# A change to a kernel

A Trainium2 kernel in raw Bass. Each change is traced through the code before it is run; then its result is given, and at the end why.

## The inputs

From the reference program:

~~~python
D_MODEL = 1024
BATCH = 1
SEQ = 256
DEPTH = 2
GRID_W = 64
CTX_LEN = 256
EPS = 1e-6
N_HEADS = 8
HEAD_DIM = 64
V_DIM = 2 * HEAD_DIM
QK_W = N_HEADS * 2 * HEAD_DIM
ATTN_W = N_HEADS * V_DIM
ROPE_HALF = HEAD_DIM // 2
ROPE_BASE = 10000.0
Q_BLOCK = 128
POOL_SIZES = (2, 4, 8, 16)
N_POOL_GROUPS = 4
POOL_W = D_MODEL
POOL_G = POOL_W // N_POOL_GROUPS
CONV_W = D_MODEL
CONV_K = 3
N_BRANCH = 3
N_MOD = 6
N_KEYS = 128
N_EXPERTS = N_KEYS * N_KEYS
PEER_HEADS = 8
PEER_TOPK = 16
PEER_QDIM = 256
PEER_HALF = PEER_QDIM // 2
PEER_CHUNK = 128
Q_OFF = 0
K_OFF = Q_OFF + QK_W
V_OFF = K_OFF + QK_W
POOL_OFF = V_OFF + ATTN_W
CIN_OFF = POOL_OFF + POOL_W
CB_OFF = CIN_OFF + CONV_W
CC_OFF = CB_OFF + CONV_W
GATE_OFF = CC_OFF + CONV_W
IN_W = GATE_OFF + N_BRANCH * D_MODEL
PLE_DIM = 256
MIX_WIDTH = D_MODEL
RET_HEAD_DIM = 128
RET_HEADS = (MIX_WIDTH // 2) // RET_HEAD_DIM
RET_WIDTH = RET_HEADS * RET_HEAD_DIM
MOBA_HEAD_DIM = 128
MOBA_WIDTH = MOBA_HEADS * MOBA_HEAD_DIM
def setup_inputs(seed=0):
    out = dict(first_inputs(seed))
    for name, value in second_inputs(seed + 1).items():
        if name != "x":
            out[name + "_2"] = value
    return out
def setup_inputs(seed=0):
    import zlib
    import numpy as np
    out = dict(_drawn_inputs(seed))
    spreads = {}
    factors = {'q_norm_g': 5.734,
     'k_norm_g': 5.631,
     'lam_vecs': 2.861,
     'attn_norm_g': 4.069,
     'pool_scale': 3.441,
     'norm_g_2': 2.954,
     'ret_norm_g_2': 6.261,
     'q_norm_g_2': 8.0,
     'k_norm_g_2': 8.0,
     'ple_norm_g_2': 15.82}
    for name, (base, spread) in spreads.items():
        noise = np.random.default_rng([zlib.crc32(name.encode()), seed]).standard_normal(out[name].shape)
        drawn = base * np.exp(spread * noise) if base else spread * noise
        out[name] = __import__('jax').numpy.asarray(drawn.astype(out[name].dtype))
    for name, factor in factors.items():
        out[name] = (out[name] * factor).astype(out[name].dtype)
    return out
~~~

## The kernel

This version passes the check below. Parts that the changes do not touch are left out, as marked.

~~~python
import itertools
import math
from contextlib import ExitStack
import numpy as np
import concourse.bass as bass
from concourse import mybir
F32 = mybir.dt.float32
U32 = mybir.dt.uint32
ALU = mybir.AluOpType
ACT = mybir.ActivationFunctionType
AX_X = mybir.AxisListType.X
P = 128
BANK = 512
D = 1024
KC = D // P
SEQ = 256
NT = 2
N_HEADS, HEAD_DIM = 8, 64
GRID_W = 64
EPS = 1e-6
POOL_SIZES = (2, 4, 8, 16)
K_OFF, V_OFF, POOL_OFF, CIN_OFF, GATE_OFF = 1024, 2048, 3072, 4096, 7168
N_EXPERTS, N_KEYS = 16384, 128
PEER_HEADS, TOPK = 8, 16
# ... lines 25 to 34 stand in the diff
N_BUCKETS, MAX_DISTANCE = 32, 2048
ROOT = math.sqrt(2.0 / math.pi)
class Counts:
# ... lines 38 to 42 left out
    def at(self, key):
# ... lines 44 to 47 left out
    def inc(self, ins, *key):
        self.n += self.step
        ins.then_inc(self.sem, self.step)
        if key:
            self.counts.put(key, self.n)
        return self.n
class Lane:
# ... lines 55 to 58 left out
    def beside(self):
        return Lane(self.name, self.e, self.ops, self.passed)
    def inc(self, ins, *key):
        self.last = self.ops.inc(ins, *key)
    def until(self, signal, value):
        if self.passed.get(signal, 0) < value:
            self.e.wait_ge(signal.sem, value)
            self.passed[signal] = value
    def wait_ge(self, of, *key):
        signal = of.ops if isinstance(of, Lane) else of
        self.until(signal, signal.counts.at(key))
# ... lines 70 to 74 left out
    def mark(self, *key):
        self.ops.counts.put(key, max(self.ops.n, 1))
def alone(program):
    for _ in program:
        pass
def together(main, sides):
    def items():
        for first, last, program in sides:
            for share in program:
                yield first + (last - first) * share
    side = items()
    due = next(side, None)
    for slot in main:
        while due is not None and due <= slot:
            due = next(side, None)
    while due is not None:
        due = next(side, None)
class Kernel:
    def __init__(self, nc, ctx, counts, dram):
        self.nc, self.d, self.counts = nc, dram, counts
        def signal(name, step):
            return Signal(ctx.enter_context(nc.semaphore(name)), counts, step)
# ... lines 97 to 100 left out
        self.sp = Lane("sp", nc.sync, signal("sp_ops", 1))
# ... lines 102 to 111 left out
        self.band_in = signal("band_landed", 16)
        self.keys_in = signal("keys_landed", 16)
        self.first_q_in = signal("first_query_weights_landed", 16)
        self.ahead_in = signal("ahead_landed", 16)
        self.tables_in = signal("tables_landed", 16)
        self.p_in = signal("p_landed", 16)
        self.stored = signal("stored", 16)
        self.mods_out = [signal(f"mods_stored{g}", 16) for g in range(3)]
# ... lines 120 to 126 stand in the diff
        self.slots = {call: {row: slot for row, (slot, _) in zip(self.peer_order(), plan)} for call, plan in self.plan_of.items()}
        def sb(name, *shape, dt=F32):
            return ctx.enter_context(nc.sbuf_tensor(name, [P, *shape], dt))
        self.h = sb("h", 4, D)
        self.xT = sb("xT", KC, BANK)
        self.w = [sb(f"w{s}", KC * BANK) for s in range(2)]
        self.big = sb("big", 4, 4 * D)
        self.merged = sb("merged", 4, D)
        self.bb = sb("bb", 16 * 256)
        self.bc = sb("bc", 6, D)
# ... lines 137 to 139 left out
        self.ident = sb("ident", P)
        self.rope = sb("rope", 2, 4, 32)
        self.small = sb("small", 640)
# ... lines 143 to 145 left out
        self.ps = ctx.enter_context(nc.psum_tensor("ps", [P, 8, BANK], F32))
# ... lines 147 to 149 left out
        self.mcol = self.small[:, 320:384]
# ... lines 151 to 156 left out
    def after(self, lane, stage):
        for e in self.engines:
            lane.wait_ge(e, "end", stage, e.name)
# ... lines 160 to 168 left out
    def load_row(self, sp, i, row, *key, dst=None):
        n = row.shape[-1]
        dst = self.bc[:, i, 0:n] if dst is None else dst
        self.row_in[i].inc(sp.e.dma_start(dst, row.broadcast_to((P, n))), "row", *key)
    def linear_load(self, sp, name, c, source, kc=KC, last=0):
        self.load_w(sp, c % 2, [(self.wk(c % 2, kc), source(c))], (name, "mm", c, last), name, c)
    def linear_sp(self, sp, name, chunks, source, kc=KC, last=0):
# ... lines 176 to 193 left out
    def transposed_pe(self, pe, name, src, n_tiles, banks=8, ready=None):
        for tile in range(n_tiles):
            if ready:
                ready(tile)
            for half in range(2):
                i = 2 * tile + half
                if i >= banks:
                    pe.wait_ge(self.act, name, "turned", i - banks)
# ... lines 202 to 205 left out
    def transposed_act(self, act, name, n_tiles, dst, banks=8):
# ... lines 207 to 216 left out
    def norm_act(self, act, name, tiles):
        junk = self.tmp[:, 0:2, :].rearrange("p a b -> p (a b)")
        for i, tile in enumerate(tiles):
            act.inc(act.x.activation(junk, self.h[:, tile, :], ACT.Square, accum_out=self.small[:, 8 + i:9 + i]))
        act.mark(name, "squares")
    def norm_pool(self, pool, name, n, col=8):
        s = self.small[:, col:col + n]
        pool.wait_ge(self.dve, name, "mean")
        pool.inc(pool.e.tensor_tensor(s, s, self.minus_half.broadcast_to((P, n)), ALU.pow), name, "rstd")
    def norm_dve(self, dve, name, tiles, dst, slots, modulated):
        n = len(tiles)
        gain = None
        if slots is not None:
            gain, shift = self.bc[:, slots[0], :], self.bc[:, slots[2], :]
            dve.wait_ge(self.row_in[slots[0]], "row", name, 0)
        if modulated:
            dve.wait_ge(self.row_in[slots[1]], "row", name, 1)
            dve.wait_ge(self.row_in[slots[2]], "row", name, 2)
            dve.inc(dve.x.scalar_tensor_tensor(out=gain, in0=self.bc[:, slots[1], :], scalar=1.0, in1=gain, op0=ALU.add, op1=ALU.mult))
        s = self.small[:, 8:8 + n]
        dve.wait_ge(self.act, name, "squares")
        dve.inc(dve.x.tensor_scalar(s, s, 1.0 / D, EPS, ALU.mult, ALU.add), name, "mean")
        dve.wait_ge(self.pool, name, "rstd")
        for i, tile in enumerate(tiles):
            rstd = self.small[:, 8 + i:9 + i]
# ... lines 242 to 252 left out
        for n, (row, dst) in enumerate(zip(rows, self.expert_rows())):
            self.load_row(sp, 3 + n, row, name, n, dst=dst)
    def expert_gain_dve(self, dve, name):
        gain, scale, _ = self.expert_rows()
        for i in range(3):
            dve.wait_ge(self.row_in[3 + i], "row", name, i)
        dve.inc(dve.x.scalar_tensor_tensor(out=gain, in0=scale, scalar=1.0, in1=gain, op0=ALU.add, op1=ALU.mult))
    def expert_norm_act(self, act, l, tile):
        act.wait_ge(self.dve, f"mix{l}", "added", tile)
        act.inc(act.x.activation(self.merged[:, tile, :], self.h[:, tile, :], ACT.Square, accum_out=self.small[:, 8 + tile:9 + tile]), f"norm2{l}0", "squares", tile)
    def expert_norm_pool(self, pool, name, tile):
        s = self.small[:, 8 + tile:9 + tile]
        pool.wait_ge(self.dve, name, "mean", tile)
        pool.inc(pool.e.tensor_tensor(s, s, self.minus_half, ALU.pow), name, "rstd", tile)
    def expert_norm_dve(self, dve, name, tile):
        s, out = self.small[:, 8 + tile:9 + tile], self.merged[:, tile, :]
        gain, _, shift = self.expert_rows()
        dve.wait_ge(self.act, name, "squares", tile)
        dve.inc(dve.x.tensor_scalar(s, s, 1.0 / D, EPS, ALU.mult, ALU.add), name, "mean", tile)
        dve.wait_ge(self.pool, name, "rstd", tile)
        dve.inc(dve.x.scalar_tensor_tensor(out=out, in0=self.h[:, tile, :], scalar=s, in1=gain, op0=ALU.mult, op1=ALU.mult))
        dve.inc(dve.x.tensor_tensor(out, out, shift, ALU.add), name, "normed", tile)
# ... lines 275 to 309 left out
        cT, slot, bank = self.small[:, 32:48], self.mod_slot[n], 6 + n % 2
# ... lines 311 to 327 left out
        ins = pe.e.matmul(self.ps[:, 6 + n % 2, P:P + 8], self.mrow[0:98, self.mod_place(n)], picked, start=True, stop=True)
        pe.inc(ins, "mod turned", n)
    def mod_out_act(self, act, n):
        l, c, at = n // 12, n % 12, self.mod_place(n)
# ... lines 332 to 346 left out
        first = 32 * (n // 12) + 8 * (n % 12)
        act.wait_ge(self.pe, "mod turned", n)
        act.inc(act.e.copy(self.mcol[:, first:first + 8], self.ps[:, 6 + n % 2, P:P + 8]), "mod column", n)
    def mod_columns_dve(self, dve, l):
        scale = self.mcol[:, 32 * l + 16:32 * l + 32].rearrange("p (k s) -> p k s", s=2)
        gain = self.small[:, 416 + 8 * l:424 + 8 * l].unsqueeze(2).broadcast_to((P, KC, 2))
        dve.wait_ge(self.bmod_in, "b_mod")
        dve.wait_ge(self.act, "mod column", 12 * l + 3)
        dve.inc(dve.x.scalar_tensor_tensor(out=scale, in0=scale, scalar=1.0, in1=gain, op0=ALU.add, op1=ALU.mult), "mod gain", l)
    def rstd_dve(self, dve, name, tiles, dst):
        n = len(tiles)
        s = self.small[:, 8:8 + n]
        dve.wait_ge(self.act, name, "squares")
        dve.inc(dve.x.tensor_scalar(s, s, 1.0 / D, EPS, ALU.mult, ALU.add), name, "mean")
        dve.wait_ge(self.pool, name, "rstd")
        for i, tile in enumerate(tiles):
            dve.inc(dve.x.tensor_scalar(dst(i), self.h[:, tile, :], self.small[:, 8 + i:9 + i], None, ALU.mult), name, "scaled", i)
# ... lines 364 to 395 left out
        dve.inc(dve.x.tensor_scalar(s, s, 1.0 / D, EPS, ALU.mult, ALU.add), name, "mean")
        dve.wait_ge(self.pool, name, "rstd")
        for tile in (2 * stream, 2 * stream + 1):
            dve.inc(dve.x.tensor_scalar(self.ba(tile), self.h[:, tile, :], self.small[:, 8 + tile:9 + tile], None, ALU.mult), name, "scaled", tile)
# ... lines 400 to 405 left out
                pe.wait_ge(self.dve, f"norm0{stream}", "scaled", tile)
# ... lines 407 to 426 left out
            pe.wait_ge(self.first_lane(k), f"norm0{tile // 2}", "modulated", k)
            return self.lhs(k, tile)
        return lhs
    def modulated_ready(self, pe, name):
        pe.wait_ge(self.act, name, "modulated", "act")
        pe.wait_ge(self.dve, name, "modulated", "dve")
# ... lines 433 to 497 left out
    def project_act(self, act, name, tiles, first, chunks, flip=0, beside=None):
# ... lines 499 to 558 left out
    def gated_sp(self, sp, l, branch, product, beside=None):
# ... lines 560 to 577 left out
    def gated_pe(self, pe, l, branch, tiles, product, beside=None):
# ... lines 579 to 613 left out
    def gated_act(self, act, l, branch, tiles, product, beside=None):
# ... lines 615 to 625 left out
    def gated_dve(self, dve, l, branch, tiles, product, first, scale_row=None, beside=None):
# ... lines 627 to 711 left out
        def scores(n):
            s, q = units[n % nu]
            pe.wait_ge(self.act, *key, "turned", n // nu, s, 1)
            if n >= 4:
                pe.wait_ge(self.act, *key, "o", n - 4)
            qkT = self.att_lane(s)
            for i in range(2):
                half = slice(64 * i, 64 * i + 64)
                ins = pe.e.matmul(self.ps[:, self.att_bank(n) + i, :], qkT[half, 0, q * P:(q + 1) * P], qkT[half, 1, :], start=True, stop=True)
            pe.inc(ins, *key, "scores", n)
# ... lines 722 to 752 left out
        scale = HEAD_DIM ** -0.5
# ... lines 754 to 792 left out
        bank = lambda n: 2 * ((n + 2) % 4)
        scale = HEAD_DIM ** -0.5
# ... lines 795 to 837 left out
            dve.inc(dve.x.tensor_scalar(ss, ss, 1.0 / P, EPS, ALU.mult, ALU.add), "att norm", l, tile, "mean")
            dve.wait_ge(self.pool, "att norm", l, tile, "rstd")
# ... lines 840 to 844 left out
            pool.wait_ge(self.dve, "att norm", l, tile, "mean")
            pool.inc(pool.e.tensor_tensor(ss, ss, self.minus_half.broadcast_to((P, 8)), ALU.pow), "att norm", l, tile, "rstd")
# ... lines 847 to 850 left out
        act.inc(act.x.activation(junk, self.h[:, tile, :], ACT.Square, accum_out=self.small[:, 8 + tile:9 + tile]), name, "squares", tile)
    def tile_mean_dve(self, dve, name, tile):
        s = self.small[:, 8 + tile:9 + tile]
        dve.wait_ge(self.act, name, "squares", tile)
        dve.inc(dve.x.tensor_scalar(s, s, 1.0 / D, EPS, ALU.mult, ALU.add), name, "mean", tile)
    def tile_rstd_pool(self, pool, name, tile):
        s = self.small[:, 8 + tile:9 + tile]
        pool.wait_ge(self.dve, name, "mean", tile)
        pool.inc(pool.e.tensor_tensor(s, s, self.minus_half, ALU.pow), name, "rstd", tile)
    def tile_normed_dve(self, dve, name, tile, gain=None):
        s, out, h = self.small[:, 8 + tile:9 + tile], self.merged[:, tile, :], self.h[:, tile, :]
        dve.wait_ge(self.pool, name, "rstd", tile)
# ... lines 863 to 866 left out
        dve.inc(ins, name, "normed", tile)
    def tile_turn_pe(self, pe, name, tile):
        for half in range(2):
# ... lines 870 to 872 left out
            pe.inc(ins, name, "turn", 2 * tile + half)
    def tile_turned_act(self, act, name, tile):
        for half in range(2):
            act.wait_ge(self.pe, name, "turn", 2 * tile + half)
            act.inc(act.e.copy(self.xT[:, 4 * half:4 * half + 4, tile * P:(tile + 1) * P],
                               self.ps[:, 4 + 2 * tile + half, :].rearrange("p (k t) -> p k t", k=4)), name, "turned", 2 * tile + half)
# ... lines 879 to 963 left out
        for half in range(2):
# ... lines 965 to 967 left out
            pe.inc(ins, f"mT{l}", "turn", 2 * tile + half)
# ... lines 969 to 971 left out
        pe.wait_ge(self.act, f"mT{l}", "turned", 2 * tile + 1)
# ... lines 973 to 984 left out
                pe.inc(ins, name, "gate", c, tile)
# ... lines 986 to 1033 left out
        for half in range(2):
            act.wait_ge(self.pe, f"mT{l}", "turn", 2 * tile + half)
            act.inc(act.e.copy(self.mixT()[:, 4 * half:4 * half + 4, tile * P:(tile + 1) * P],
                               self.ps[:, 4 + 2 * tile + half, :].rearrange("p (k t) -> p k t", k=4)), f"mT{l}", "turned", 2 * tile + half)
# ... lines 1038 to 1233 left out
    def layer1_dve(self, dve):
# ... lines 1235 to 1253 left out
        dve.wait_ge(self.row_in[3], "row", "pool scale", 1)
        for c in range(2):
            self.gate1_dve(dve, 2 + c)
            sg, scale = self.gate_rows(c), self.pool_scale1()[:, c * BANK:(c + 1) * BANK]
# ... lines 1258 to 1278 left out
    def aheadT(self):
        return self.merged[:, 0:2, :].rearrange("p a b -> p (a b)").rearrange("p (k t) -> p k t", k=KC)
    def ahead_w(self):
        return self.wk(0), self.w[1][:, 0:3 * D].rearrange("p (k g n) -> p k g n", k=KC, g=3)
    def ahead_prep_sp(self, sp):
        sp.wait_ge(self.pe, "peer00", "scores", STEPS - 1)
        rows = [self.d["norm2_g"][0:1, :], self.mod_row(0, 1, 3)(1), self.mod_row(0, 1, 3)(0)]
        for i, row in enumerate(rows):
            self.load_row(sp, 1 + i, row, "norm201", i, dst=self.bb[:, i * D:(i + 1) * D])
        sp.wait_ge(self.dve, "ctx", "conv", "all")
# ... lines 1289 to 1316 stand in the diff
    def ahead_sp(self, sp):
# ... lines 1318 to 1329 left out
    def ahead_gate_pe(self, pe):
        xT = self.aheadT()
# ... lines 1332 to 1359 left out
    def ahead_pe(self, pe):
        xT, place = self.aheadT(), self.ahead_place()
        proj_w, conv_w = self.ahead_w()
        for turn in range(KC):
            yield self.ahead_at(turn, 0)
            pe.wait_ge(self.w_in[0], "w", "ahead proj", turn)
            if turn:
                pe.wait_ge(self.dve, "ahead", "convolved", turn - 1)
            else:
                self.modulated_ready(pe, "norm10")
                pe.wait_ge(self.act, "peer01", "q out", 15)
            for i in range(2):
                for k in range(KC):
                    yield self.ahead_at(turn, (8 * i + k) / 40)
                    ins = pe.e.matmul(self.ps[:, 6 + i, :], xT[:, k, i * P:(i + 1) * P], proj_w[:, k, :], start=k == 0, stop=k == KC - 1)
                pe.inc(ins, "ahead", "proj", turn, i)
            pe.wait_ge(self.w_in[1], "w", "ahead conv", turn)
            for n, g in enumerate((2, 0, 1)):
                if n == 1:
                    pe.wait_ge(self.act, "ahead", "copied", turn)
                for k in range(KC):
                    if not k % 2:
                        yield self.ahead_at(turn, (16 + 6 * n + 0.75 * k) / 40)
                    ins = pe.e.matmul(place[g], conv_w[:, k, g, :], xT[:, k, :], start=k == 0, stop=k == KC - 1)
                pe.inc(ins, "ahead", "conv", turn, g)
        yield from self.ahead_gate_pe(pe)
# ... lines 1386 to 1427 left out
    def side_plan(self, name, stages, first, last):
        total = sum(time for _, time, _ in stages)
        plan, at, n = {"emptied": []}, first, 0
        for stage, time, by in stages:
# ... lines 1432 to 1434 left out
            at, n = at + length, n + len(by)
        self.plans[name] = plan
    def slot(self, name, stage, share, lag=0):
        at, length, _ = self.plans[name][stage]
# ... lines 1439 to 1653 left out
    def ctx_pe(self, pe):
        name, v = "ctx", self.ctx_views()
        lhs = lambda k, i: v["xT"][:, k, i * P:(i + 1) * P]
        yield self.slot(name, "q", 0)
        pe.wait_ge(self.act, "ctx xT")
        yield from self.side_linear_pe(pe, name, "q", 2, lhs)
        yield from self.ctx_att_pe(pe)
        yield from self.side_gated_pe(pe, name, "gate0", None, lhs, None)
        yield from self.side_conv_pe(pe, name, "conv", lambda k: v["xT"][:, k, :])
        yield from self.side_gated_pe(pe, name, "gate2", "conv", lhs, v["convT"], (self.dve, name, "conv", "all"))
        yield from self.side_linear_pe(pe, name, "pool", 2, lhs)
        yield self.slot(name, "band", 0)
        pe.wait_ge(self.act, name, "pooled in")
        pe.wait_ge(self.band_in, "ctx band")
        yield from self.side_band_pe(pe, name, "band", v["pooled_in"], v["band"])
        yield from self.side_gated_pe(pe, name, "gate1", "pool", lhs, v["convT"], (self.act, name, "pooled"))
        for n in range(4):
            yield self.slot(name, "turn", n / 4)
            if n == 0:
                pe.wait_ge(self.dve, name, "gate1", "merged", 1, 1)
            bank = self.side_take(pe, name, "turn", n)
            for j in range(4):
                c = 4 * (n % 2) + j
                ins = pe.e.transpose(self.ps[:, bank, j * P:(j + 1) * P], v["merged"][n // 2][:, c * P:(c + 1) * P], self.ident[:, :])
            pe.inc(ins, name, "turn", n)
        yield self.slot(name, "mix", 0)
        pe.wait_ge(self.act, name, "mT")
        yield from self.side_linear_pe(pe, name, "mix", 2, lhs)
# ... lines 1682 to 1783 left out
    def ctx_att_pe(self, pe):
        name, v = "ctx", self.ctx_views()
        cols = lambda head: slice(head * P, (head + 1) * P)
        def turn_qk(head):
            if head == 0:
                pe.wait_ge(self.dve, name, "q normed")
            bank = self.side_take(pe, name, "att", 3 * head)
# ... lines 1791 to 1794 left out
        def scores(u):
            head, i = u // 2, u % 2
            bank = self.side_take(pe, name, "att", 3 * head + 1 + i)
            pe.wait_ge(self.act, name, "qk turned", head)
            qkT = v["qkT"][head % 2]
            for a in range(2):
                half = slice(64 * a, 64 * a + 64)
                if a:
                    pe.wait_ge(pe, name, "half", u)
                ins = pe.e.matmul(self.ps[:, bank, a * SEQ:(a + 1) * SEQ], qkT[half, i * P:(i + 1) * P], qkT[half, SEQ:2 * SEQ], start=True, stop=True)
                pe.inc(ins, name, "scores" if a else "half", u)
        def turn(u):
            bank = self.side_bank(name, "att", 3 * (u // 2) + 1 + u % 2)
# ... lines 1808 to 1811 left out
        def output(u):
            bank = self.side_bank(name, "att", 3 * (u // 2) + 1 + u % 2)
# ... lines 1814 to 1829 left out
    def ctx_att_act(self, act):
        name, v = "ctx", self.ctx_views()
        bank = lambda u: self.side_bank(name, "att", 3 * (u // 2) + 1 + u % 2)
# ... lines 1833 to 1863 left out
    def ctx_att_dve(self, dve):
        name, v = "ctx", self.ctx_views()
        lam = self.small[:, 80:84]
        for u in range(16):
            i = u % 2
            m, e, bank = v["m"][i], v["e"][i], self.side_bank(name, "att", 3 * (u // 2) + 1 + i)
            yield self.ctx_unit_slot(u, 1)
            dve.wait_ge(self.pe, name, "scores", u)
# ... lines 1872 to 1887 left out
        for n in range(4):
            yield self.slot(name, "gate0", 0.3, 4)
            dve.wait_ge(self.pool, name, "o rstd")
            dve.inc(dve.x.tensor_tensor(o(n), o(n), ss[:, 4 * n:4 * n + 4].unsqueeze(2).broadcast_to((P, 4, P)), ALU.mult))
            dve.inc(dve.x.tensor_tensor(o(n), o(n), v["att_gain"].unsqueeze(1).broadcast_to((P, 4, P)), ALU.mult))
    def peer_views(self):
# ... lines 1894 to 1897 left out
        v = dict(cand=flat[:, 0:256], cand2=flat[:, 256:512], hot=flat[:, 512:1024].rearrange("p (i k j) -> p i k j", i=2, k=TOPK),
# ... lines 1899 to 1906 left out
                 xT=self.tmp2[:, :, :].rearrange("p a b -> p (a b)").rearrange("p (k t) -> p k t", k=KC),
# ... lines 1908 to 1910 left out
    def peer_order(self):
        order = [("u", e) for e in range(PART)]
        for part in range(PARTS):
            for i in range(0, PART, 2):
                order += [("v", PART * part + i), ("v", PART * part + i + 1)]
                if part + 1 < PARTS:
# ... lines 1917 to 1943 stand in the diff
        both = [(i, 0, 2) for i in range(4, 16)]
        return [(i, 0, 1) for i in range(4)] + both[:2] + [(i, 1, 2) for i in range(4)] + both[2:]
    def ahead_of(self, stream, step):
        if step:
# ... lines 1948 to 1954 stand in the diff
        return max(n for n, (i, t0, t1) in enumerate(self.query_items(stream)) if i in chosen and t0 <= tile < t1)
    def pairs(self, part):
        return slice(part % 4 * PART, part % 4 * PART + PART)
    def peer_sp(self, sp, l, stream, row):
        name = f"peer{l}{stream}"
        for c in range(4):
            last = self.last_query(stream, range(4 * c, 4 * c + 4), 1)
# ... lines 1962 to 1973 stand in the diff
                self.load_row(sp, n + 1, self.d["norm_g_2"][n:n + 1, :], f"norm2nd{n}", 0, dst=self.gain2(n))
    def token_bank(self, half):
        return (0, 1, 5, 6)[half]
    def peer_pe(self, pe, l, stream):
        name, p = f"peer{l}{stream}", self.peer_views()
        ring = self.slots[l, stream]
        items = self.query_items(stream)
        def tokens_turned(tile):
# ... lines 1982 to 1986 left out
            pe.wait_ge(self.act, f"{name} xT", "turned", 2 * tile + 1)
        def query(n):
            i, t0, t1 = items[n]
            c, g = i // 4, i % 4
            if stream or n > 1:
                pe.wait_ge(self.w_in[c % 2], "w", name, c)
                w = self.wk(c % 2)
            else:
                pe.wait_ge(self.first_q_in, "first wq", l)
                w = self.first_w()
            if n >= 3:
                pe.wait_ge(self.act, name, "q out", n - 3)
            for k in range(KC):
                ins = pe.e.matmul(self.ps[:, 5 + n % 3, t0 * P:t1 * P], w[:, k, g * P:(g + 1) * P], p["xT"][:, k, t0 * P:t1 * P],
                                  start=k == 0, stop=k == KC - 1)
            pe.inc(ins, name, "q", n)
        def scores(step):
            tile, head = step // PEER_HEADS, step % PEER_HEADS
            pe.wait_ge(self.act, name, "q out", self.last_query(stream, (2 * head, 2 * head + 1), tile))
            pe.wait_ge(self.keys_in, f"peer{l}0", "keys")
            if step:
                pe.wait_ge(self.dve, name, "ranked", step - 1)
            if step >= 3 and step % 2:
                pe.wait_ge(self.dve, name, "eidxT", step // 2 - 1)
            elif step >= 4:
                pe.wait_ge(self.dve, name, "diag", step // 2 - 2)
            for i in range(2):
                g = 2 * head + i
                ins = pe.e.matmul(p["score"][:, i * P:(i + 1) * P], p["qT"][:, tile, g, :], p["keys"][:, g * P:(g + 1) * P], start=True, stop=True)
            pe.inc(ins, name, "scores", step)
        def turn(src, dst):
            for j in range(4):
                ins = pe.e.matmul(dst[32 * j:32 * j + 32, :], src, self.ident[:, j:P:4], start=True, stop=True)
# ... lines 2020 to 2025 left out
        def turn_weights(part):
# ... lines 2027 to 2032 stand in the diff
                for j in range(4):
                    first = (4 * (half % 2) + j) * P
# ... lines 2035 to 2052 stand in the diff
            for n in range(2, 4):
                query(n)
            scores(1)
            pe.wait_ge(self.dve, f"norm2{l}0", "normed", 1)
            tokens_turned(1)
        paced = self.query_order(stream)
        for at, (kind, e) in enumerate(self.peer_order()):
            yield at
            part, n = e // PART, e % PART
# ... lines 2062 to 2067 stand in the diff
                    scores(step + 2)
                if k == at_turn and step % 2 == 0:
# ... lines 2070 to 2072 left out
                turn_weights(part)
            if n == 1:
# ... lines 2075 to 2080 stand in the diff
                    for j in range(2):
                        if not half:
                            pe.wait_ge(self.gathered[slots[j]], name, "v", e - 1 + j)
# ... lines 2084 to 2090 left out
    def peer_act(self, act, l, stream):
        name, p = f"peer{l}{stream}", self.peer_views()
        def tokens_turned(tile):
            for half in range(2):
                act.wait_ge(self.pe, f"{name} xT", "turn", 2 * tile + half)
                act.inc(act.e.copy(p["xT"][:, 4 * half:4 * half + 4, tile * P:(tile + 1) * P],
                                   self.ps[:, (2 if tile else 4) + half, :].rearrange("p (k t) -> p k t", k=4)), f"{name} xT", "turned", 2 * tile + half)
        def query(n):
            i, t0, t1 = self.query_items(stream)[n]
            act.wait_ge(self.pe, name, "q", n)
            act.inc(act.e.copy(p["qT"][:, t0:t1, i, :], self.ps[:, 5 + n % 3, t0 * P:t1 * P].rearrange("p (t n) -> p t n", n=P)), name, "q out", n)
        if stream:
            for half in range(4):
                act.wait_ge(self.pe, f"{name} xT", "turn", half)
# ... lines 2105 to 2118 stand in the diff
                query(n)
            self.gate_exp_act(act, name, p, 0)
            for n in range(2, 4):
                query(n)
# ... lines 2123 to 2125 left out
        for at, (kind, e) in enumerate(self.peer_order()):
            yield at
            if kind == "u":
                for q in paced.get(e, ()):
# ... lines 2130 to 2135 stand in the diff
                    act.wait_ge(self.dve, name, "inner", e // PART)
                    if e >= PART:
                        act.wait_ge(self.pe, name, "weights turned", e // PART - 1)
                    act.inc(act.e.activation(p["g2"], p["g1"], ACT.Tanh), name, "tanh", e // PART)
                if l and e == 168:
                    act.wait_ge(self.dve, name, "summed h", 0)
# ... lines 2142 to 2153 left out
    def route_dve(self, dve, l, name, p, step):
        tile, cols = step // PEER_HEADS, slice(step % PEER_HEADS * TOPK, step % PEER_HEADS * TOPK + TOPK)
        dve.wait_ge(self.pe, name, "scores", step)
# ... lines 2157 to 2180 left out
        row = p["row"]
# ... lines 2182 to 2197 left out
    def diag_dve(self, dve, name, p, part):
        dve.wait_ge(self.pe, name, "weights turned", part)
        if part >= 2:
            dve.wait_ge(self.pe, name, "sum", 16 * (part - 2) + 15)
# ... lines 2202 to 2206 left out
    def summed_dve(self, dve, name, p, tile, t, h):
        dve.wait_ge(self.row_in[0], "row", name, "gate")
        dve.wait_ge(self.pe, name, "sum", 64 * tile + 63)
        for half in range(2):
            c = slice(half * BANK, (half + 1) * BANK)
            dve.inc(dve.x.tensor_tensor(t[:, c], self.ps[:, 2 + half, :], self.bc[:, 0, c], ALU.mult))
        dve.mark(name, "summed", tile)
        for half in range(2):
            c = slice(half * BANK, (half + 1) * BANK)
            dve.inc(dve.x.tensor_tensor(h[:, c], h[:, c], t[:, c], ALU.add))
        dve.mark(name, "summed h", tile)
    def peer_dve(self, dve, l, stream):
        name, p = f"peer{l}{stream}", self.peer_views()
# ... lines 2220 to 2230 stand in the diff
        if not stream:
            self.mix_residual_dve(dve, l, 1, 0)
            if l:
                self.bias_dve(dve)
# ... lines 2235 to 2243 stand in the diff
            if kind == "v":
                if e % PART == 0:
# ... lines 2246 to 2253 stand in the diff
                if not step:
                    routing = itertools.chain(self.route_dve(dve, l, name, p, 1), routing)
            slot = self.slots[l, stream]["u", e]
            dve.wait_ge(self.gathered[slot], name, "u", e)
            if e % P == 0:
                dve.until(dve.ops, dve.last)
            row = self.ring_row(slot)
# ... lines 2261 to 2265 left out
            if step % 2 == 0 and k == self.ahead_of(stream, step)[2]:
                dve.wait_ge(self.pe, name, "experts turned", part)
                if part >= 2:
                    dve.wait_ge(self.pe, name, "sum", 16 * (part - 2) + 15)
# ... lines 2270 to 2272 left out
            if l and e == 200:
                dve.wait_ge(self.row_in[1], "row", "norm2nd0", 0)
                self.tile_normed_dve(dve, "norm2nd0", 0, self.gain2(0))
            if e % PART == PART - 1:
# ... lines 2277 to 2303 stand in the diff
                if e % TOPK == 0:
                    pool.wait_ge(self.dve, name, "experts", e // TOPK)
                table, index = self.d["u"], p["eidx"][tile][:, e % P:e % P + 1]
            else:
# ... lines 2308 to 2310 left out
                table, index = self.d["v"], p["eidxT"][part % 2][:, i:i + 1]
# ... lines 2312 to 2348 left out
    def second_setup_act(self, act):
        b4 = self.bias.rearrange("p (h q k) -> p h q k", h=4, q=2)
        for qt in range(2):
            for a in range(2):
                act.wait_ge(self.pe, "bias mm", qt, a)
                act.inc(act.e.copy(b4[:, 2 * a:2 * a + 2, qt, :], self.ps[:, 4 + 2 * qt + a, :].rearrange("p (h k) -> p h k", h=2)), "bias", qt, a)
    def second_setup_pool(self, pool):
        b4 = self.bias.rearrange("p (h q k) -> p h q k", h=4, q=2)
        for qt in range(2):
            pool.wait_ge(self.act, "bias", qt, 1)
            pool.inc(pool.e.affine_select(out=b4[:, :, qt, :], in_=b4[:, :, qt, :], compare_op=ALU.is_ge, fill=NEG_INF, base=qt * P,
                                          pattern=[[0, 4], [-1, SEQ]], channel_multiplier=1), "masked", qt)
    def in2_cols(self, c):
        part, turn, s = (0, c // 2, c % 2) if c < 4 else (1, c % 2, (c - 4) // 2)
        first = turn * 2048 + part * 1024 + s * BANK
# ... lines 2364 to 2371 stand in the diff
        self.in2_sp(sp, i, range(2))
        if i == 0:
            self.after(sp, "peer10")
# ... lines 2375 to 2396 left out
    def second_pe(self, pe, i):
        if not i:
            pe.wait_ge(self.dve, "norm2nd0", "normed", 0)
            self.tile_turn_pe(pe, "x2T0", 0)
        pe.wait_ge(self.act, f"x2T{i}", "turned", 1)
        for c, t in self.in2_order():
# ... lines 2403 to 2411 left out
            if (c, t) == (0, 0):
                pe.wait_ge(self.dve, f"norm2nd{i}", "normed", 1)
# ... lines 2414 to 2430 left out
        pe.wait_ge(self.dve, f"norm ple{i}", "normed", 0)
# ... lines 2432 to 2436 left out
        pe.wait_ge(self.dve, f"norm ple{i}", "normed", 1)
# ... lines 2438 to 2443 left out
        if not i:
            pe.wait_ge(self.dve, "norm2nd1", "normed", 0)
# ... lines 2446 to 2682 left out
    def ret_squares_act(self, act, i, pair):
        act.wait_ge(self.dve, "heads", i, pair, "centred")
        if pair:
            act.wait_ge(self.dve, "ret norm", i, 0, "mean")
        act.inc(act.e.activation(self.mrow[:, :].rearrange("p (t n) -> p t n", t=2), self.merged[:, 0:2, pair * 256:(pair + 1) * 256],
                                 ACT.Square), "heads", i, pair, "squares")
    def heads2_softmax_dve(self, dve, i, pair):
        key = ("heads", i, pair)
        for s in range(2):
# ... lines 2692 to 2694 left out
            dve.wait_ge(self.pe, *key, "scores", s)
# ... lines 2696 to 2718 left out
    def heads2_dve(self, dve, i):
# ... lines 2720 to 2722 left out
        dve.wait_ge(self.row_in[4 + i], "row", "ret gain", i)
# ... lines 2724 to 2734 left out
    def ret_centred_dve(self, dve, i, pair):
        x = self.ret_pair(pair)
        mean = self.small[:, 392 + 4 * pair:396 + 4 * pair].rearrange("p (t s) -> p t s", t=2)
# ... lines 2738 to 2741 left out
    def ret_squares_dve(self, dve, i, pair):
        ss = self.small[:, 384 + 4 * pair:388 + 4 * pair]
        dve.wait_ge(self.act, "heads", i, pair, "squares")
        dve.inc(dve.x.reduce_sum(ss, self.mrow[:, :].rearrange("p (a d) -> p a d", d=P), AX_X))
        dve.inc(dve.x.tensor_scalar(ss, ss, 1.0 / P, EPS, ALU.mult, ALU.add), "ret norm", i, pair, "mean")
    def ret_scaled_dve(self, dve, i, pair):
        dve.wait_ge(self.pool, "ret norm", i, pair, "rstd")
# ... lines 2749 to 2759 left out
    def program_sp(self):
# ... lines 2761 to 2772 left out
        for t in range(2):
            sp.wait_ge(self.dve, "second h", 1, t)
            self.stored.inc(sp.e.dma_start(self.d["out"].rearrange("b (t p) d -> p (b t) d", p=P)[:, t, :], self.h[:, t, :]), "out", t)
        sp.wait_ge(self.stored, "out", 1)
# ... lines 2777 to 2784 stand in the diff
        self.end(pe, "peer10")
        self.second_pe(pe, 0)
# ... lines 2787 to 2917 left out
~~~

## The check

Each version is built for the chip and then run in the instruction-level simulator with its race detector on. The run must end, and the outputs must be finite and agree with the reference within bounds. A version can fail by a data race, a semaphore race, a deadlock, NaN or inf, wrong values, a read of memory that it has not written, or a refusal by the build. The simulator fills memory that was never written with NaN and refuses most reads of bytes that still belong to an earlier tile.

## Change 1, to the kernel above

~~~diff
--- before.py
+++ after.py
@@ -25,10 +25,10 @@
 STEPS = 2 * PEER_HEADS
 RING, LAG = 16, 2
 RING_BESIDE = 10
-WIDE, WIDE_FROM, WIDE_TO = 8, 40, 464
 QUERY_PACE, QUERY_PACE_1 = 1.6, 2.6
 AHEAD_TURN, AHEAD_GATE = 24, 14
 PART, PARTS = 32, 8
+EARLY_Q, PREP_AT = (489, 491, 493, 500, 504), (17, 21)
 RET_HEADS = 4
 AHEAD_GATES = 4
 NEG_INF = -1e30
@@ -120,7 +120,7 @@
         self.proj_out = signal("proj_stored", 16)
         self.conv_out_sem = signal("conv_stored", 16)
         self.gate_in = [signal(f"gate_rows_landed{c}", 16) for c in range(2)]
-        self.gathered = [signal(f"gathered{s}", 16) for s in range(RING + WIDE)]
+        self.gathered = [signal(f"gathered{s}", 16) for s in range(RING)]
         self.w_release, self.mod_slot = [None] * 4, {}
         self.plans, self.beside_call = {}, {}
         self.plan_of = {call: self.ring_plan(*call) for call in ((0, 0), (0, 1), (1, 0))}
@@ -1289,28 +1289,31 @@
         self.taps_in.inc(sp.e.dma_start(self.small[:, 288:312].rearrange("p (k t) -> p k t", t=3), self.d["conv_w"][1]), "taps", 1)
     def ahead_row(self, t):
         return self.tmp[:, 2 * t:2 * t + 2, :].rearrange("p a b -> p (a b)")
-    def ahead_prep_pe(self, pe):
-        for k in range(KC):
+    def ahead_prep_pe(self, pe, turn):
+        if turn:
+            pe.wait_ge(self.act, "norm10", "half modulated", "act")
+            pe.wait_ge(self.dve, "norm10", "half modulated", "dve")
+        for k in range(4 * turn, 4 * turn + 4):
             for t in range(2):
                 if not k:
                     pe.wait_ge(self.dve, "norm10", "scaled", t)
                 first = k % 2 * SEQ + t * P
-                ins = pe.e.transpose(self.ps[:, k // 2, first:first + P], self.ahead_row(t)[:, k * P:(k + 1) * P], self.ident[:, :])
+                ins = pe.e.transpose(self.ps[:, 2 + k // 2 % 2, first:first + P], self.ahead_row(t)[:, k * P:(k + 1) * P], self.ident[:, :])
             if k % 2:
                 pe.inc(ins, "norm10", "turn", k // 2)
-    def ahead_modulated(self, lane, banks):
+    def ahead_modulated(self, lane, turn):
         lane.wait_ge(self.dve, "mod gain", 1)
-        for bank in banks:
-            lane.wait_ge(self.pe, "norm10", "turn", bank)
-            for k in (2 * bank, 2 * bank + 1):
-                at = 32 + 2 * k
-                shift, gain = self.mcol[:, at:at + 1], self.mcol[:, at + 16:at + 17]
-                out, turned = self.aheadT()[:, k, :], self.ps[:, bank, k % 2 * SEQ:(k % 2 + 1) * SEQ]
-                if lane is self.act:
-                    lane.inc(lane.e.activation(out, turned, ACT.Identity, scale=gain, bias=shift))
-                else:
-                    lane.inc(lane.e.tensor_scalar(out, turned, gain, shift, ALU.mult, ALU.add))
-        lane.mark("norm10", "modulated", lane.name)
+        side = 0 if lane is self.act else 1
+        lane.wait_ge(self.pe, "norm10", "turn", 2 * turn + side)
+        for k in (4 * turn + 2 * side, 4 * turn + 2 * side + 1):
+            at = 32 + 2 * k
+            shift, gain = self.mcol[:, at:at + 1], self.mcol[:, at + 16:at + 17]
+            out, turned = self.aheadT()[:, k, :], self.ps[:, 2 + side, k % 2 * SEQ:(k % 2 + 1) * SEQ]
+            if lane is self.act:
+                lane.inc(lane.e.activation(out, turned, ACT.Identity, scale=gain, bias=shift))
+            else:
+                lane.inc(lane.e.tensor_scalar(out, turned, gain, shift, ALU.mult, ALU.add))
+        lane.mark("norm10", "modulated" if turn else "half modulated", lane.name)
     def ahead_at(self, turn, share):
         g = max(turn - KC, 0)
         return (AHEAD_TURN * (min(turn, KC) + share * (turn < KC)) + AHEAD_GATE * (g + share * (turn >= KC))) / (AHEAD_TURN * KC + AHEAD_GATE * AHEAD_GATES)
@@ -1917,27 +1920,20 @@
                     order += [("u", PART * (part + 1) + i), ("u", PART * (part + 1) + i + 1)]
         return order
     def ring_plan(self, l, stream):
-        free = [(slot, None) for slot in range(RING_BESIDE if (l, stream) == (0, 0) else RING)]
+        order = self.peer_order()
+        if stream:
+            free = [(slot, None) for slot in range(RING_BESIDE, RING)]
+            free += [(at % RING_BESIDE, ("peer00", at)) for at in range(len(order) - RING_BESIDE, len(order))]
+        else:
+            free = [(slot, None) for slot in range(RING if l else RING_BESIDE)]
         plan = []
-        for at in range(len(self.peer_order())):
-            if l and at == WIDE_FROM:
-                free = [(RING + i, "queries") for i in range(WIDE)] + free
-            if l and at == WIDE_TO:
-                free = [(slot, before) for slot, before in free if slot < RING]
+        for at in range(len(order)):
             slot, before = free.pop(0)
             plan.append((slot, before))
-            free.append((slot, at))
+            free.append((slot, (f"peer{l}{stream}", at)))
         return plan
     def ring_row(self, slot):
-        if slot < RING:
-            return self.big[:, slot // 4, slot % 4 * D:(slot % 4 + 1) * D]
-        slot -= RING
-        return self.w[slot // 4][:, slot % 4 * D:(slot % 4 + 1) * D]
-    def wide_emptied(self, lane, half):
-        order, name = self.peer_order(), "peer10"
-        places = [at for at, (slot, _) in enumerate(self.plan_of[1, 0]) if slot >= RING and (slot - RING) // 4 == half]
-        lane.wait_ge(self.dve, name, "dot", max(order[at][1] for at in places if order[at][0] == "u"))
-        lane.wait_ge(self.pe, name, "sum", max(order[at][1] for at in places if order[at][0] == "v") // 2)
+        return self.big[:, slot // 4, slot % 4 * D:(slot % 4 + 1) * D]
     def query_items(self, stream):
         if stream:
             return [(i, 0, 2) for i in range(16)]
@@ -1948,7 +1944,7 @@
             return 2, 8, 12
         return 4 if stream else 8, 14, 15
     def query_order(self, stream):
-        first = 6 if stream else 4
+        first = 4
         n, pace = len(self.query_items(stream)), QUERY_PACE_1 if stream else QUERY_PACE
         return {e: [q for q in range(first, n) if int((q - first) * pace) == e] for e in range(PART)}
     def last_query(self, stream, chosen, tile):
@@ -1962,12 +1958,12 @@
             self.load_w(sp, c % 2, [(self.wk(c % 2), self.columns("peer_wq", l, c))], (name, "q", last), name, c)
             if c == 0 and l:
                 self.bias_sp(sp)
-            if c == 1:
-                if stream:
-                    sp.wait_ge(self.dve, "peer00", "summed", 1)
-                else:
-                    sp.wait_ge(self.dve, f"norm2{l}{stream}", "normed")
+            if c == 1 and not stream:
+                sp.wait_ge(self.dve, f"norm2{l}{stream}", "normed")
                 self.load_row(sp, 0, row(5), name, "gate")
+        if stream:
+            sp.wait_ge(self.dve, "peer00", "summed", 1)
+            self.load_row(sp, 0, row(5), name, "gate")
         if l:
             sp.wait_ge(self.pe, name, "q", len(self.query_items(stream)) - 1)
             for n in range(2):
@@ -2027,6 +2023,7 @@
             pe.wait_ge(self.dve, name, "weights", part)
             pe.inc(turn(p["g2"], p["turnedW"]), name, "weights turned", part)
         if stream:
+            yield EARLY_Q[0]
             pe.wait_ge(self.dve, f"norm2{l}{stream}", "normed")
             pe.wait_ge(self.dve, "peer00", "dot", 2 * P - 1)
             for half in range(4):
@@ -2035,18 +2032,18 @@
                     ins = pe.e.transpose(self.ps[:, self.token_bank(half), j * P:(j + 1) * P], self.merged[:, 2 + half // 2, first:first + P], self.ident[:, :])
                 pe.inc(ins, f"{name} xT", "turn", half)
             pe.wait_ge(self.act, f"{name} xT", "turned", 3)
+            for n in range(4):
+                yield EARLY_Q[1 + n]
+                query(n)
+                if n % 2:
+                    scores(n // 2)
+            yield None
         else:
             pe.wait_ge(self.dve, f"norm2{l}0", "normed", 0)
             tokens_turned(0)
-        for n in range(2):
-            query(n)
-        scores(0)
-        if stream:
-            for n in range(2, 6):
+            for n in range(2):
                 query(n)
-            scores(1)
-            self.ahead_prep_pe(pe)
-        else:
+            scores(0)
             self.mix_product_pe(pe, l, 1, 1)
             if l:
                 pe.wait_ge(self.dve, "line")
@@ -2062,6 +2059,8 @@
             if kind == "u":
                 for q in paced.get(e, ()):
                     query(q)
+                if stream and e in PREP_AT:
+                    self.ahead_prep_pe(pe, PREP_AT.index(e))
                 step, k = e // TOPK, e % TOPK
                 at_scores, at_turn, _ = self.ahead_of(stream, step)
                 if k == at_scores and step + 2 < STEPS:
@@ -2075,6 +2074,9 @@
                 pe.wait_ge(self.dve, name, "diag", part)
                 if part == 4:
                     pe.wait_ge(self.dve, name, "summed", 0)
+                if stream and not part:
+                    pe.wait_ge(self.dve, "peer00", "summed", 1)
+                    self.modulated_ready(pe, "norm10")
             if n % 2:
                 m, slots = n // 4, [ring["v", e - 1 + j] for j in range(2)]
                 for half in range(2):
@@ -2105,14 +2107,11 @@
                 k, t = 4 * (half % 2), half // 2 * P
                 act.inc(act.e.copy(p["xT"][:, k:k + 4, t:t + P], self.ps[:, self.token_bank(half), :].rearrange("p (k t) -> p k t", k=4)),
                         f"{name} xT", "turned", half)
-            act.wait_ge(self.dve, "peer00", "summed h", 1)
-            self.norm_act(act, "norm10", [0, 1])
-            for n in range(4):
+            for n in range(2):
                 query(n)
             self.gate_exp_act(act, name, p, 0)
-            for n in range(4, 6):
+            for n in range(2, 4):
                 query(n)
-            self.ahead_modulated(act, (0, 1))
         else:
             tokens_turned(0)
             for n in range(2):
@@ -2130,6 +2129,11 @@
                     query(q)
                 if e == (5 if stream else 6):
                     self.gate_exp_act(act, name, p, 1)
+                if stream and e == 6:
+                    act.wait_ge(self.dve, "peer00", "summed h", 1)
+                    self.norm_act(act, "norm10", [0, 1])
+                if stream and e in PREP_AT:
+                    self.ahead_modulated(act, PREP_AT.index(e))
                 if e % TOPK == 11 and e // TOPK + 2 < STEPS:
                     self.gate_exp_act(act, name, p, e // TOPK + 2)
                 if e % PART == PART - 1:
@@ -2220,11 +2224,7 @@
         def tokens(tile):
             for half in range(2):
                 dve.inc(dve.x.tensor_copy(self.ps[:, half, :], self.merged[:, 2 * stream + tile, half * BANK:(half + 1) * BANK]))
-        if stream:
-            self.mod_columns_dve(dve, 1)
-            self.rstd_dve(dve, "norm10", [0, 1], self.ahead_row)
-            dve.inc(dve.x.memset(self.bc[:, 5, BANK:BANK + SEQ + 2], 0.0))
-        else:
+        if not stream:
             tokens(0)
             for a in range(2):
                 dve.inc(dve.x.memset(p["diag"][a], 0.0))
@@ -2235,9 +2235,6 @@
         alone(self.route_dve(dve, l, name, p, 0))
         if not stream:
             self.mix_last_dve(dve, l)
-        if stream:
-            self.ahead_modulated(dve, (2, 3))
-            dve.wait_ge(self.act, "norm10", "modulated", "act")
         routing = iter(())
         for at, (kind, e) in enumerate(self.peer_order()):
             yield at
@@ -2246,8 +2243,12 @@
                     self.diag_dve(dve, name, p, e // PART)
                 continue
             tile, part, step, k = e // P, e // PART, e // TOPK, e % TOPK
+            if stream and not e:
+                dve.wait_ge(self.act, f"{name} xT", "turned", 3)
             if e == P or stream and not e:
                 tokens(tile)
+            if stream:
+                self.ahead_prep_dve(dve, p, e)
             if k == 0:
                 alone(routing)
                 routing = self.route_dve(dve, l, name, p, step + 2) if step + 2 < STEPS else iter(())
@@ -2277,27 +2278,41 @@
                 self.gelu_dve(dve, name, p, part, routing)
                 if part == 4:
                     self.summed_dve(dve, name, p, 0, self.merged[:, 2 * stream, :], self.h[:, 2 * stream, :])
-        self.summed_dve(dve, name, p, 1, self.merged[:, 2 * stream + 1, :], self.h[:, 2 * stream + 1, :])
+        if l or stream:
+            self.summed_dve(dve, name, p, 1, self.merged[:, 2 * stream + 1, :], self.h[:, 2 * stream + 1, :])
+    def ahead_prep_dve(self, dve, p, e):
+        if e == 6:
+            self.summed_dve(dve, "peer00", p, 1, self.merged[:, 1, :], self.h[:, 1, :])
+            self.mod_columns_dve(dve, 1)
+            dve.inc(dve.x.memset(self.bc[:, 5, BANK:BANK + SEQ + 2], 0.0))
+        elif e == 9:
+            s = self.small[:, 8:10]
+            dve.wait_ge(self.act, "norm10", "squares")
+            dve.inc(dve.x.tensor_scalar(s, s, 1.0 / D, EPS, ALU.mult, ALU.add), "norm10", "mean")
+        elif e in (14, 15):
+            t = e - 14
+            dve.wait_ge(self.pool, "norm10", "rstd")
+            dve.inc(dve.x.tensor_scalar(self.ahead_row(t), self.h[:, t, :], self.small[:, 8 + t:9 + t], None, ALU.mult), "norm10", "scaled", t)
+        elif e - 1 in PREP_AT:
+            self.ahead_modulated(dve, PREP_AT.index(e - 1))
     def peer_pool(self, pool, l, stream):
         name, p = f"peer{l}{stream}", self.peer_views()
         order, plan = self.peer_order(), self.plan_of[l, stream]
-        if stream:
-            self.norm_pool(pool, "norm10", 2)
         for at, (kind, e) in enumerate(order):
             yield at
+            if stream and at == 16:
+                self.norm_pool(pool, "norm10", 2)
             tile, part, (slot, before) = e // P, e // PART, plan[at]
             if at == 4 and not stream:
                 self.expert_norm_pool(pool, f"norm2{l}0", 1)
             if at == 6 and not stream:
                 pool.wait_ge(self.pe, f"mix{l}", "mm", 1, 1)
-            if before == "queries":
-                pool.wait_ge(self.pe, name, "q", len(self.query_items(stream)) - 1)
-            elif before is not None:
-                held, b = order[before]
+            if before is not None:
+                held, b = order[before[1]]
                 if held == "u":
-                    pool.wait_ge(self.dve, name, "dot", b)
+                    pool.wait_ge(self.dve, before[0], "dot", b)
                 else:
-                    pool.wait_ge(self.pe, name, "sum", b // 2)
+                    pool.wait_ge(self.pe, before[0], "sum", b // 2)
             if kind == "u":
                 if l and e == 192:
                     self.tile_rstd_pool(pool, "norm2nd0", 0)
@@ -2364,8 +2379,6 @@
         return slice(first, first + BANK)
     def in2_sp(self, sp, i, chunks):
         for c in chunks:
-            if not i and c < 2:
-                self.wide_emptied(sp, c)
             self.load_w(sp, c % 2, [(self.wk(c % 2), self.columns("w_in_2", i, self.in2_cols(c).start // BANK))], (f"in2{i}", "mm", c, 1), f"in2{i}", c)
     def second_sp(self, sp, i):
         d, g = self.d, self.small[:, 128:384]
@@ -2777,8 +2790,9 @@
     def program_pe(self):
         pe = self.pe
         self.layer0_pe(pe)
-        together(self.peer_pe(pe, 0, 0), [(0, 1, self.ctx_pe(pe.beside()))])
-        together(self.peer_pe(pe, 0, 1), [(25, 512, self.ahead_pe(pe.beside()))])
+        second = self.peer_pe(pe, 0, 1)
+        together(self.peer_pe(pe, 0, 0), [(0, 1, self.ctx_pe(pe.beside())), (0, 1, itertools.takewhile(lambda at: at is not None, second))])
+        together(second, [(25, 512, self.ahead_pe(pe.beside()))])
         self.end(pe, "peer01")
         self.layer1_pe(pe)
         alone(self.peer_pe(pe, 1, 0))
~~~

### Trace

1. The diff, hunk by hunk.
- Constants: WIDE* go; `EARLY_Q = (489, 491, 493, 500, 504)` and `PREP_AT = (17, 21)` come. `QUERY_PACE_1` stays 2.6.
- `gathered`: 24 semaphores become 16.
- `ahead_prep_pe`, `ahead_modulated`: two turns, PSUM banks 2 and 3 instead of 0 to 3.
- `ring_plan`, `ring_row`: stream 1 starts on slots 10..15, then on peer00's last ten; the rows in `self.w` go.
- `query_order`: `first` is 4 for stream 1, before 6.
- `peer_sp`: the gate row load of stream 1 moves behind all four weight chunks.
- `peer_pe`: turns, queries 0..3 and scores 0, 1 of peer01 run early, up to `yield None`; prep at e=17 and 21; new waits at part 0.
- `peer_act`, `peer_dve`, `peer_pool`: norm10 work moves into the loop; peer00's `summed` tile 1 moves to e=6 of peer01.
- `in2_sp` loses `wide_emptied`; `program_pe` runs `second` as a side of peer00, then as main beside `ahead_pe`, still `(25, 512, ...)`.

2. Generator handoff. `itertools.takewhile(lambda at: at is not None, second)` consumes the `None`, and `second` is later resumed at the loop, whose first yield is 0. The side follows ctx with first 0 and last 1, so its shares are slot numbers in peer00. Nothing is lost or repeated.

3. Does PE block for ever early in peer00? The order has 32 + 7*64 + 32 = 512 places, and 480..511 are v of part 7. At 504 `scores(1)` waits for `"ranked", 0` of peer01, so DVE must leave peer00 without PE's last sums. DVE's final `summed` for tile 1 is now skipped by `if l or stream`. Its `diag` 7 wait on "weights turned" 7 belongs to part 7's start, before 489. DVE can reach `route_dve(..., 0)`. Where norm201's Pool step is queued lies in omitted lines; no finding there.

4. Score bank at step 0, which has no wait on earlier readers of its own. PE has passed `pe.wait_ge(self.dve, name, "diag", part)` for part 7 at n=1, slot 481. DVE's earlier peer00 score reads precede that diag in its queue. Closed.

5. Token banks 0, 1. Early transposes wait for peer00 `"dot", 2 * P - 1`; DVE's `tokens(0)` at e=0 waits for ACT `"turned", 3`. Both directions are ordered. Banks 5 and 6 follow norm201 "normed", which comes after the ctx mix.

6. Ring. peer00's slot is `at % 10`, so the list starts with slot 502 % 10 = 2, held by v 224+22 = 246. Pool's wait is sum 246 // 2 = 123, which covers v 246 and 247. Peer01's place 6 takes it. Places 0..5 take slots 10..15 with no ring wait, but u 0 waits for `"experts", 0`, which follows scores 0, PE's ctx work and ACT's q out 1. Ordered.

7. Banks 2, 3. `ahead_prep_pe(0)` at e=17 waits for "scaled" 0 and 1 (DVE e=14, 15), behind `summed_dve` at e=6, which reads both banks after sum 127. Turn 1 waits for both "half modulated" marks. Part 0's first sum at slot 33 waits for `modulated_ready`. The reuse closes on every side.

8. Norm chain: ACT squares at e=6 wait for "summed h" 1 (DVE e=6); DVE mean at e=9; Pool rstd at place 16, whose earlier gathers need only peer00 sums; DVE scaled at 14, 15. ACT's `gate_exp` 1 at e=5 needs part of route 1 from DVE; the route's pace lies in omitted lines, so it stays open but carries no verdict. The gate row load waits for "summed" 1 before overwriting `bc[:, 0]`. That holds.

9. Query pace against the side program. `query_order` places query q at `int((q - first) * pace)` with pace 2.6. Before: q=15 gives int(9*2.6) = 23. Now: q=4 at 0, q=5 at 2, q=10 at 15, q=13 at int(23.4) = 23, q=14 at 26, q=15 at int(28.6) = 28. In the first 32 places of the order, place and e agree, so q 14 and q 15 are issued by PE at slots 26 and 28.

10. Does anything on PE need them sooner? `ahead_pe` first yields `ahead_at(0, 0)` = 0, which `together` maps to 25 + 487*0 = 25. When `second` yields 25, `while due is not None and due <= slot` calls `next(side)` before the main body of 25 runs. The side then executes, for turn 0, `pe.wait_ge(self.w_in[0], ...)`, `self.modulated_ready(pe, "norm10")` and `pe.wait_ge(self.act, "peer01", "q out", 15)`. `pe.beside()` shares `e` and `ops` with the main lane, so this wait stands in the same TensorE instruction stream, ahead of the matmuls of q 14 and q 15.

11. Can the wait be met anyway? `"q out", 15` is written by ACT's `query(15)` after `act.wait_ge(self.pe, name, "q", 15)`, at ACT e=28. ACT's own list puts q 14 at 26, where it stops on PE "q" 14. The wait is on ACT's own completion counter, which only later ACT instructions can raise, and those stand behind that stop. PE waits for ACT's q out 15 and ACT for PE's q 14, which lies behind PE's wait. Before the change q 15 sat at 23, ahead of 25, so the same wait was satisfiable. The cycle does not depend on timing.

12. Could `modulated_ready` save or alter it? Prep turn 1 is at 21, so it is met and PE arrives at the q out wait. The `w_in[0]` wait stands in front of it; if that stalled instead, the result would still be a stall.

13. Weighing: the ordering of ring slots, banks 2, 3 and the gate row holds in the printed lines, and no earlier race shows. The slot 25 wait is certain on every schedule: TensorE is expected to stand for ever at the start of `ahead_pe`, with ACT stopped at query 14. The forecast is a deadlock.

Verdict before the run: it deadlocks (chance of passing: 4 in 100).

### Result

The version deadlocked.

~~~text
DeadlockException: Deadlock detected!
simulate(): machine quiescent with 47 timeline(s) still parked — deadlock:
  core 0 I-12570: parked on SemWait { wait: SyncWait { sync_type: semaphore, id: 101, ant_name: Some("act_ops"), wait_mode: sem_ge_imm, wait_value: Some(369), wait_reg: None }, receive_overhead_ns: 11 }
  core 0 I-18597: parked on SemWait { wait: SyncWait { sync_type: semaphore, id: 102, ant_name: Some("dve_ops"), wait_mode: sem_ge_imm, wait_value: Some(1381), wait_reg: None }, receive_overhead_ns: 8 }
  core 0 I-242: parked on SemWait { wait: SyncWait { sync_type: semaphore, id: 100, ant_name: Some("pe_ops"), wait_mode: sem_ge_imm, wait_value: Some(541), wait_reg: None }, receive_overhead_ns: 0 }
  core 0 I-4048: parked on SemWait { wait: SyncWait { sync_type: semaphore, id: 101, ant_name: Some("act_ops"), wait_mode: sem_ge_imm, wait_value: Some(370), wait_reg: None }, receive_overhead_ns: 29 }
[cut]
~~~

## Trying a fix

Step 11 found this cycle. The waits fit `"q out", 14` as 368, slot 27's `gate_exp_act` as 369 and `"q out", 15` as 370; `pe_ops` 541 is likely query 15's matmuls. Engine names and ACT's own wait are not among the printed lines.

~~~diff
--- before.py
+++ after.py
@@ -26,5 +26,5 @@
 RING, LAG = 16, 2
 RING_BESIDE = 10
-QUERY_PACE, QUERY_PACE_1 = 1.6, 2.6
+QUERY_PACE, QUERY_PACE_1 = 1.6, 2.1
 AHEAD_TURN, AHEAD_GATE = 24, 14
 PART, PARTS = 32, 8
~~~

With twelve paced queries, 2.1 puts q 14 at 21 and q 15 at int(23.1) = 23, both before the side starts at 25. Queries 5 and 7 come at 2 and 6, ahead of `scores` at 4 and 18, and PE and ACT share the list. The new risk is a race or stall further on, in peer01's later parts or in peer10 without the wide ring, which the deadlock kept from running. Chance of passing: 85 in 100.

The patched version passed the check.

The passing run confirms that moving queries 14 and 15 before place 25 ends the stall, and that no second fault showed in the simulator; the patched version was not run on a chip. The try's count for `gate_exp_act` and the place of 541 rested on left-out lines and stay unproven. The patch cures the fault. It gives up only the wider spacing of the paced queries; no part of the change is taken back.

## Why change 1 failed

The rule comes from the code: every query of "peer01" must be issued on the tensor engine before `ahead_pe` waits for `pe.wait_ge(self.act, "peer01", "q out", 15)`, and that side program starts at place 25. In the earlier passing kernel `first = 6` kept the last query ahead of it.

The cycle follows from program order, and the Trainium skill's page "Debugging Trainium Hangs" lists unsatisfiable waits among the causes of a hang, so harm is expected on a chip, where it was not run.

The trace in hindsight. Steps 9 to 11 decided it: 26 and 28 against the side's start at 25.

Step 8 is false in "whose earlier gathers need only peer00 sums". The gather of u 0 also waits for `"experts", 0`, as step 6 itself says; places 0..5 have no ring wait, and places 6..15 wait for sums. The outcome is unaffected.

Step 5's "which comes after the ctx mix" and step 8's route pace rested on left-out lines. The patched version keeps the early queries, ring handoff and shared banks and passes, so those doubts close for the simulator.

To carry over. When a change moves the first index or the pace of a paced issue schedule, or the start of a side program beside it, recompute the place of its last item and compare it with the place where a side program on the same engine first waits for that item's consumer.
